# A change to a kernel

A Trainium2 kernel in Tile for eight cores. Each change is traced through the code before it is run; then its result is given, and at the end why.

## The inputs

From the reference program:

~~~python
D_MODEL = 1024
BATCH = 1
SEQ = 512
DEPTH = 1
CHUNK = 64
Q_BLOCK = 128
FOX_HEADS = 8
FOX_HEAD_DIM = 64
FOX_WIDTH = FOX_HEADS * FOX_HEAD_DIM
MLSTM_HEADS = 4
MLSTM_INNER = D_MODEL
MLSTM_V_DIM = MLSTM_INNER // MLSTM_HEADS
MLSTM_QK_DIM = MLSTM_V_DIM // 2
CONV_WIDTH = 4
D_FF = -(-(8 * D_MODEL) // (3 * 256)) * 256
FOX_FORGET_BIAS = 3.0
MLSTM_FORGET_BIAS = 3.0
LN_EPS = 1e-5
IN_SPLITS = (FOX_WIDTH, FOX_WIDTH, FOX_WIDTH, FOX_HEADS,
             MLSTM_INNER, MLSTM_INNER, MLSTM_HEADS, MLSTM_HEADS, MLSTM_INNER,
             D_MODEL, D_MODEL)
D_IN = sum(IN_SPLITS)
kernel_name = "hybrid_fox_mlstm_adaln_deepnorm_block"
_first_inputs = setup_float32
_narrow_inputs = setup_float32
~~~

The reference program's inputs, by name, type and shape, before any split over the cores:

~~~text
x: bfloat16 [1, 512, 1024]
c: bfloat16 [1, 1024]
w_ada: bfloat16 [1, 1024, 6144]
b_ada: bfloat16 [1, 6144]
w_in: bfloat16 [1, 1024, 6672]
b_in: bfloat16 [1, 6672]
conv_w: bfloat16 [1, 4, 1024]
conv_b: bfloat16 [1, 1024]
w_mq: bfloat16 [1, 4, 256, 128]
w_mk: bfloat16 [1, 4, 256, 128]
mh_norm_g: bfloat16 [1, 1024]
w_pa: bfloat16 [1, 512, 1024]
w_pb: bfloat16 [1, 1024, 1024]
w_out: bfloat16 [1, 1024, 1024]
ln1_g: bfloat16 [1, 1024]
ln1_b: bfloat16 [1, 1024]
w_ffn_in: bfloat16 [1, 1024, 5632]
w_ffn_down: bfloat16 [1, 2816, 1024]
ln2_g: bfloat16 [1, 1024]
ln2_b: bfloat16 [1, 1024]
~~~

## The kernel

This version passes the check below. Parts that the changes do not touch are left out, as marked.

~~~python
from concourse import mybir
import concourse.bass as bass
from concourse.libnrt import PhysicalAddress, get_dma_mask_from_physical, logical_to_physical_core_id
from concourse.kernels.custom_comms.operand import DstId, remote_transfer
BF = mybir.dt.bfloat16
F32 = mybir.dt.float32
AF = mybir.ActivationFunctionType
OP = mybir.AluOpType
AX = mybir.AxisListType
ET = mybir.EngineType
G = [list(range(8))]
ALPHA = 2.0 ** 0.25
EPS = 1e-5
C_FQ, C_FK, C_FV, C_FF = 0, 512, 1024, 1536
C_MU, C_MV, C_MI, C_MF, C_MO = 1544, 2568, 3592, 3596, 3600
C_GA, C_GB = 4624, 5648
def input_shard_spec():
    a = ("core_a", "core_b", "hbm")
    h = ("core_a", "core_b")
    return {
# ... lines 21 to 28 stand in the diff
        "w_pa": (None, None, a),
        "w_ffn_down": (None, a, None),
    }
def kernel(tc, ins, outs):
    nc = tc.nc
    SP, ACT, DVE, PE, PL = nc.sync, nc.scalar, nc.vector, nc.tensor, nc.gpsimd
    ds = bass.ds
    with tc.sbuf_pool(name="sb", bufs=1) as p, tc.psum_pool(name="ps", bufs=1) as pp:
        def T(name, shape, dt=BF, tag=None):
            return p.tile(shape, dt, name=name, tag=tag or name)
        def B(name, dt=F32):
            return pp.tile([128, 512], dt, name=name, tag="b", bufs=8)
        def after(inst, on):
# ... lines 42 to 54 stand in the diff
        oall = T("oall", [128, 2, 8, 256])
# ... lines 56 to 64 stand in the diff
                i = names.index(nm)
# ... lines 66 to 94 stand in the diff
            PL.memset(ident[:], 0.0)
            PL.affine_select(out=ident[:], in_=ident[:], compare_op=OP.not_equal, fill=1.0, base=0,
                             pattern=[[-1, 128]], channel_multiplier=1)
            identf = T("identf", [128, 128], F32)
            PL.memset(identf[:], 0.0)
            PL.affine_select(out=identf[:], in_=identf[:], compare_op=OP.not_equal, fill=1.0, base=0,
# ... lines 101 to 103 left out
            PL.memset(wn[:, :, 192:194], 0.0)
            warm = T("warm", [1, 1], F32)
            DVE.memset(warm[:], 0.0)
            nhalf = T("nhalf", [128, 4], F32)
            DVE.memset(nhalf[:], -0.5)
            onesf = T("onesf", [128, 128], F32)
            DVE.memset(onesf[:], 1.0)
            zeros = T("zeros", [128, 512])
# ... lines 112 to 119 stand in the diff
            DVE.memset(self_[:], 0.0)
            rows = T("rows", [40, 128])
            DVE.memset(rows[:], 0.0)
# ... lines 123 to 145 stand in the diff
                for i, src in enumerate(srcs):
                    DVE.bn_stats(st[:, 6 * i:6 * i + 6], src)
                DVE.tensor_copy(st[0:64, w:2 * w], st[64:128, 0:w])
                DVE.tensor_copy(st[64:128, w:2 * w], st[0:64, 0:w])
                mv = T("mv" + nm, [128, 2], F32)
# ... lines 151 to 159 stand in the diff
            ACT.activation(sc_th[:], cT[:], AF.Tanh, scale=0.5)
            cs1 = T("cs1", [128, 1], F32)
# ... lines 162 to 169 stand in the diff
                for j in range(n):
                    PE.matmul(ps[:, j:j + 1], lhsT=wada[:, 128 * (lo + j):128 * (lo + j + 1)], rhs=cs[:],
                              start=True, stop=True)
                part = T(f"modp{lo}", [128, n], F32)
                ACT.copy(part[:], ps[:, 0:n])
                return part
            def mod_sum(lo, n, allp):
                mod = T(f"mod{lo}", [128, n], F32)
                DVE.tensor_reduce(mod[:], allp[:].rearrange("p r f -> p f r"), axis=AX.X, op=OP.add)
                DVE.tensor_tensor(out=mod[:], in0=mod[:], in1=badaT[:, lo:lo + n], op=OP.add)
                return mod
            def norm_gather(src, mv, rs, nm, names2, mid=None):
# ... lines 182 to 187 left out
                for i, (lo, hi) in enumerate(((0, 128), (128, 512))):
                    ps = B("psT" + nm, BF)
                    for j in range(lo, hi, 128):
                        PE.transpose(ps[:, j - lo:j - lo + 128], n_[:, j:j + 128], ident[:])
                    last = (ACT.copy if i else DVE.tensor_copy)(nT[:, lo:hi], ps[:, 0:hi - lo])
                    if i == 0 and mid:
                        mid()
                    waits.append(exch(names2[i], nT[:, lo:hi], **AG))
                return waits, last
            psb = B("psbada")
            PE.matmul(psb[:, 0:48], lhsT=bada[:], rhs=ident[0:48, 0:48], start=True, stop=True)
            ACT.copy(badaT[:], psb[:, 0:48])
# ... lines 200 to 205 stand in the diff
            w_h[1]()
            tri = T("tri", [128, 128])
            PL.memset(tri[:], 1.0)
            PL.affine_select(out=tri[:], in_=tri[:], compare_op=OP.is_ge, fill=0.0, base=0,
                             pattern=[[1, 128]], channel_multiplier=-1)
            maskneg = T("maskneg", [128, 128])
            PL.memset(maskneg[:], 0.0)
            PL.affine_select(out=maskneg[:], in_=maskneg[:], compare_op=OP.is_ge, fill=-1e30, base=0,
                             pattern=[[-1, 128]], channel_multiplier=1)
            qaug = T("qaug", [128, 512])
            PL.memset(qaug[64:128, :], 1.0)
            wqk = oall[:, 0, :, 0:128]
# ... lines 218 to 332 stand in the diff
                      start=True, stop=False, skip_group_check=True)
            for q in range(2):
                for s_ in (1, 2, 3):
                    PE.matmul(nF[:, :, s_:4], lhsT=ones[:, 0:128], rhs=nh[:, q, :, 0:4 - s_], start=False,
# ... lines 337 to 349 stand in the diff
            DVE.tensor_copy(nFs[:], psC[:, 4:8])
            psr = B("psrow")
# ... lines 352 to 408 stand in the diff
                ps = psS[i] = B("psS")
                w = 128 * (i + 1)
                PE.matmul(ps[:, w - 128:w], lhsT=ident[:], rhs=maskneg[:], start=True, stop=False, skip_group_check=True)
                PE.matmul(ps[:, 0:w], lhsT=qaug[:, 128 * i:w], rhs=kaug[:, 0:w], start=False, stop=True,
                          skip_group_check=True)
            nm = T("nm", [128, 4], F32)
            sm = T("sm", [128, 4], F32)
            rc = T("rc", [128, 4], F32)
            def fox_max(i):
                DVE.tensor_reduce(nm[:, i:i + 1], psS[i][:, 0:128 * (i + 1)], axis=AX.X, op=OP.max, negate=True)
# ... lines 419 to 425 left out
            def nat_mm(t):
                psns[t] = B(f"psnat{t}")
                PE.matmul(psns[t][:, 0:NW], lhsT=ones[:, 0:128], rhs=brn[:, 0:NW], start=True, stop=False)
                for k in range(8):
                    PE.matmul(psns[t][:, 0:NW], lhsT=hT[:, k, 128 * t:128 * t + 128], rhs=wn[:, k, :],
                              start=False, stop=k == 7)
            W = [T(f"W{j}", [128, 512 - 128 * j]) for j in range(4)]
            psST = [None] * 4
            def st_mm(j):
                w = 512 - 128 * j
                ps = B("psST")
                PE.matmul(ps[:, 0:w], lhsT=mkT[:, 128 * j:128 * j + 128], rhs=mqT[:, 128 * j:512], start=True, stop=True)
# ... lines 438 to 448 stand in the diff
            fox_exp(3)
            nat_mm(1)
            fox_S(2)
            ACT.copy(nat[:, 1, :], psns[1][:, 0:194])
            fox_max(2)
            fox_exp(2)
            nat_mm(2)
            fox_S(1)
            ACT.copy(nat[:, 2, :], psns[2][:, 0:194])
# ... lines 458 to 461 left out
            ACT.copy(nat[:, 3, :], psns[3][:, 0:194])
            fox_max(0)
            DVE.tensor_reduce(ecol[:], mdg[:], axis=AX.X, op=OP.add)
            DVE.tensor_tensor(out=ecol[:], in0=nFs[:], in1=ecol[:], op=OP.subtract)
# ... lines 466 to 469 left out
            psN, psD = B("psN"), B("psD")
            for i in range(4):
                for j in range(i + 1):
# ... lines 473 to 485 stand in the diff
                w = 512 - 128 * j
                for i in range(j, 4):
                    PE.transpose(ps[:, 128 * (i - j):128 * (i - j) + 128], P[i][:, 128 * j:128 * j + 128], ident[:])
                (ACT.copy if j % 2 == 0 else DVE.tensor_copy)(PT[j][:], ps[:, 0:w])
            rden = T("rden", [128, 4], F32)
            rd2 = T("rd2", [128, 4], F32)
            DVE.scalar_tensor_tensor(out=rden[:], in0=psD[:, 0:4], scalar=-1.0, in1=ecol[:], op0=OP.mult, op1=OP.max)
            DVE.tensor_tensor(out=rden[:], in0=psD[:, 0:4], in1=rden[:], op=OP.max)
            for i in (1, 0):
# ... lines 495 to 500 stand in the diff
                for k in range(8):
                    PE.matmul(psmo[:, 128 * t:128 * t + 128], lhsT=hT[:, k, 128 * t:128 * t + 128], rhs=wmo[:, k, :],
                              start=False, stop=k == 7)
            mth = T("mth", [128, 512])
            ACT.activation(mth[:], psmo[:], AF.Tanh, scale=0.5)
            w_hs()
            hb = T("hb", [128, 2], F32)
            DVE.tensor_scalar(out=hb[:], in0=bcol[:, 2:4], scalar1=0.5, scalar2=None, op0=OP.mult)
            ghalf = T("ghalf", [128, 128])
            DVE.tensor_scalar(out=ghalf[:], in0=mhg[:], scalar1=0.5, scalar2=None, op0=OP.mult)
            gth = [T("gth0", [128, 512]), T("gth1", [128, 512])]
            def gate_mm(gi, wg):
                ps = B("psg")
                for k in range(8):
                    PE.matmul(ps[:], lhsT=wg[:, k, :], rhs=hT[:, k, :], start=k == 0, stop=k == 7)
                ACT.activation(gth[gi][:], ps[:], AF.Tanh, scale=0.5, bias=hb[:, gi:gi + 1])
            gs = T("gs", [128, 4, 128])
            def gs_op(t):
                DVE.scalar_tensor_tensor(out=gs[:, t, :], in0=mth[:, 128 * t:128 * t + 128], scalar=1.0, in1=ghalf[:],
# ... lines 520 to 525 stand in the diff
                    PE.matmul(psO[0:64, 128 * i:128 * i + 128], lhsT=nat[:, j, 128:192],
# ... lines 527 to 569 stand in the diff
            for b_ in range(4):
                PE.matmul(psya[:], lhsT=wpa[:, b_, :], rhs=atta[:, b_, :], start=b_ == 0, stop=b_ == 3)
# ... lines 572 to 577 stand in the diff
            wo = T("wo", [128, 8, 1024])
            wov = ins["w_out"][0].rearrange("(k p) f -> p k f", p=128)
            def halves(name, src):
                t_ = T(name, [128, 512])
                for hh in range(2):
                    SP.dma_start(out=t_[64 * hh:64 * hh + 64, :],
                                 in_=src[0:1, 512 * hh:512 * hh + 512].broadcast_to([64, 512]))
                return t_
            for q in range(4):
                d_ = SP.dma_start(out=wo[:, 2 * q:2 * q + 2, :], in_=wov[:, 2 * q:2 * q + 2, :])
                if q == 0:
                    after(d_, n_ready)
                if q == 2:
                    after(d_, hm_ready)
            l1g = halves("l1g", ins["ln1_g"])
            l1b = halves("l1b", ins["ln1_b"])
            SP.dma_start(out=wada[:, 3072:6144], in_=ins["w_ada"][0][:, 3072:6144])
            wf = T("wf", [128, 8, 704])
            wfv = ins["w_ffn_in"][0].rearrange("(k p) f -> p k f", p=128)
            SP.dma_start(out=wf[:, :, 0:352], in_=wfv[:, :, ds(pid * 352, 352)])
            SP.dma_start(out=wf[:, :, 352:704], in_=wfv[:, :, ds(pid * 352 + 2816, 352)])
            wd = T("wd", [128, 3, 1024], tag="D")
# ... lines 600 to 618 stand in the diff
                    for k in range(4):
                        PE.matmul(ps[:, 128 * k:128 * k + 128],
                                  lhsT=gcol[:, 4 * q + k:4 * q + k + 1].to_broadcast([128, 128]), rhs=ident[:],
                                  start=True, stop=True)
                    ACT.copy(out[:, 512 * q:512 * q + 512], ps[:])
            for hf in range(2):
                for r in range(4):
                    for k in range(8):
                        rr = 4 * hf + r
                        PE.matmul(psy[hf][:, 64 * r:64 * r + 64], lhsT=wpb[:, k, 128 * rr:128 * rr + 128],
                                  rhs=hma[:, k, :], start=k == 0, stop=k == 7)
# ... lines 630 to 677 left out
            warmup(13)
            pso = [B("pso0"), B("pso1")]
            for q in range(2):
                for a_ in range(2):
                    PE.matmul(pso[q][:, 0:256], lhsT=al[:, a_, :], rhs=x1[:, 256 * q:256 * q + 256], start=a_ == 0,
# ... lines 683 to 688 stand in the diff
            l2g = halves("l2g", ins["ln2_g"])
            l2b = halves("l2b", ins["ln2_b"])
            DVE.tensor_scalar(out=badaT[:, 32:40], in0=badaT[:, 32:40], scalar1=1.0, scalar2=None, op0=OP.add)
            mod3 = mod_sum(24, 24, moda3)
            g2h = T("g2h", [128, 8])
            DVE.tensor_copy(g2h[:], mod3[:, 16:24])
            g2bc = T("g2bc", [128, 1024])
            bcast_row(g2h, g2bc)
# ... lines 697 to 703 stand in the diff
                i_ = h2A[0][:, :, 0, h, :] if j == 0 else h2A[1][:, :, j - 1, h, :]
                DVE.tensor_scalar(out=hT2[:, k, :].rearrange("p (t r q) -> p r t q", t=4, r=8),
                                  in0=i_.rearrange("p r (t q) -> p r t q", t=4),
                                  scalar1=mod3[:, 8 + k:9 + k], scalar2=mod3[:, k:k + 1], op0=OP.mult, op1=OP.add)
# ... lines 708 to 711 left out
            for k in range(3):
                m = MS[k][1]
                DVE.tensor_tensor(out=wd[0:m, k, :], in0=wd[0:m, k, :], in1=g2bc[0:m, :], op=OP.mult)
# ... lines 715 to 733 left out
            def down_mm(ps, c, tp, ks):
                for k in ks:
                    for t in (2 * tp, 2 * tp + 1):
                        m = MS[k][1]
                        PE.matmul(ps[:, 256 * (t % 2):256 * (t % 2) + 256], lhsT=hid[0:m, k, 128 * t:128 * t + 128],
                                  rhs=wd[0:m, k, 256 * c:256 * c + 256], start=k == 0 and t % 2 == 0, stop=k == 2,
                                  skip_group_check=True)
            CS = ((0, 0), (1, 0), (0, 1), (1, 1))
            for c, (hf, q) in enumerate(CS):
# ... lines 743 to 747 left out
                for tp in range(2):
                    down_mm(pss[tp], cw, tp, (2,) if c == 0 else (0, 1, 2))
                    (ACT.copy if tp else DVE.tensor_copy)(part[:, c, 2 * tp:2 * tp + 2, :].rearrange("p t f -> p (t f)"),
                                                          pss[tp][:])
                r_waits.append(exch(f"r{c}", part[:, c], rearrange="R (S q) t f -> S (R q) t f", sizes={"S": 8}))
            for w_ in r_waits:
                w_()
            for c, (hf, q) in enumerate(CS):
                for t in range(4):
                    PE.matmul(pso[q][64 * hf:64 * hf + 64, 0:256], lhsT=rsel[:, 64 * t:64 * t + 64], rhs=recv[:, c, t, :],
# ... lines 758 to 775 stand in the diff
                (SP if hf else ACT).dma_start(out=ov[:, :, 512 * hf + 256 * i:512 * hf + 256 * i + 256],
                                              in_=oall[64 * hf:64 * hf + 64, i])
~~~

## The check

Each version is built for the chip and then run in the instruction-level simulator with its race detector on. The run must end, and the outputs must be finite and agree with the reference within bounds. A version can fail by a data race, a semaphore race, a deadlock, NaN or inf, wrong values, a read of memory that it has not written, or a refusal by the build. The simulator fills memory that was never written with NaN and refuses most reads of bytes that still belong to an earlier tile. Tile gives a tile its slot at its first write; tiles of one tag take their slots in the order in which the code first writes them, while other ready work may be reordered; a deadlock over slots is found when the kernel is built.

## Change 1, to the kernel above

~~~diff
--- before.py
+++ after.py
@@ -21,8 +21,8 @@
         "x": (None, a, None),
         "c": (None, a),
         "w_ada": (None, a, None),
-        "conv_w": (None, None, h),
-        "conv_b": (None, h),
+        "conv_w": (None, None, a),
+        "conv_b": (None, a),
         "w_mq": (None, h, None, None),
         "w_mk": (None, h, None, None),
         "mh_norm_g": (None, a),
@@ -42,13 +42,14 @@
             tc.add_manual_dep(inst.ins, on.ins.name,
                               mybir.DependencyInfo(mybir.DependencyClass.Sync, mybir.DependencyReason.DATA),
                               reason="load behind an exchange")
+        ux = T("ux", [128, 512])
         moda1 = T("moda1", [128, 8, 16], F32)
         moda2 = T("moda2", [128, 8, 8], F32)
         moda3 = T("moda3", [128, 8, 24], F32)
         hA = [T(f"hA{i}", [128, 8, n, 2, 64]) for i, n in ((0, 1), (1, 3))]
         gA = [T(f"gA{i}", [128, 8, 64]) for i in range(2)]
         atta = T("atta", [128, 4, 512])
-        hsa = T("hsa", [128, 8, 8], F32)
+        hsa = T("hsa", [128, 2, 24], F32)
         hma = T("hma", [128, 8, 64])
         h2A = [T(f"h2A{i}", [128, 8, n, 2, 64]) for i, n in ((0, 1), (1, 3))]
         recv = T("recv", [128, 4, 4, 256])
@@ -56,9 +57,9 @@
         def fl(t):
             return t[:].rearrange("p r j h t -> p r (j h t)")
         rdst = [recv[:, c] for c in range(4)]
-        names = ["moda1", "h0", "h1", "ga", "gb", "att", "hs", "hm", "moda2", "moda3", "h20", "h21", "r0", "r1", "r2", "r3", "o0", "o1"]
-        dests = [moda1[:], fl(hA[0]), fl(hA[1]), gA[0][:], gA[1][:], atta[:], hsa[:], hma[:], moda2[:], moda3[:],
-                 fl(h2A[0]), fl(h2A[1])] + rdst + [oall[:, 0], oall[:, 1]]
+        names = ["moda1", "h0", "h1", "ga", "gb", "att", "hs", "hm", "moda2", "moda3", "h20", "h21", "r0", "r1", "r2", "r3", "o0", "o1", "u"]
+        dests = [moda1[:], fl(hA[0]), fl(hA[1]), gA[0][:], gA[1][:], atta[:], hsa[:, 1], hma[:], moda2[:], moda3[:],
+                 fl(h2A[0]), fl(h2A[1])] + rdst + [oall[:, 0], oall[:, 1], ux[:]]
         with tc.collective(replica_groups=G, shared_outs=dests, sems=len(dests)) as cc, \
                 tc.manual_schedule(engines={ET.PE, ET.Activation, ET.DVE, ET.SP, ET.Pool}):
             def exch(nm, src, **kw):
@@ -66,29 +67,41 @@
                 d = dests[i]
                 inc = cc.remote_dma_broadcast_einops(d, src, remote_sem=cc.sems[i], **kw)
                 return lambda: cc.wait_inc(cc.sems[i], inc, acquire=[d])
+            def pair_send(nm, src):
+                i = names.index(nm)
+                for arm in tc.SwitchCoreId([ET.Pool]):
+                    phys = logical_to_physical_core_id(arm.logical ^ 1, arm.node_id_4, trn_type="TRN2")
+                    mask = get_dma_mask_from_physical(arm.pa.phys, phys)
+                    assert mask == 0xFFFF
+                    cc.remote_dma_fused([remote_transfer(
+                        dst_ids=[DstId(rid=arm.pa.rid, pnc=PhysicalAddress.from_phys(phys).pnc)],
+                        dma_engine_mask=mask, remote_sem=cc.sems[i].sem, src=src, dst=dests[i])])
+                return lambda: cc.wait_inc(cc.sems[i], 16, acquire=[dests[i]])
             AG = dict(repeat="R p f -> S p R f")
             TOK = dict(rearrange="R p (S t) -> S p R t", sizes={"S": 8})
             xo = T("xo", [128, 512])
             SP.dma_start(out=xo[0:64, :], in_=ins["x"][0][:, 0:512])
             ACT.dma_start(out=xo[64:128, :], in_=ins["x"][0][:, 512:1024])
             cT = T("cT", [128, 1])
-            SP.dma_start(out=cT[:], in_=ins["c"][0].rearrange("(p o) -> p o", o=1))
+            ACT.dma_start(out=cT[:], in_=ins["c"][0].rearrange("(p o) -> p o", o=1))
+            pid = SP.partition_id()
+            hd = pid // 2
             wada = T("wada", [128, 6144])
             SP.dma_start(out=wada[:, 0:2048], in_=ins["w_ada"][0][:, 0:2048])
+            win = ins["w_in"][0].rearrange("(k p) f -> p k f", p=128)
+            wmu = T("wmu", [128, 8, 128], tag="D")
+            SP.dma_start(out=wmu[:], in_=win[:, :, ds(pid * 128 + C_MU, 128)])
             bada = T("bada", [48, 128])
             SP.dma_start(out=bada[:], in_=ins["b_ada"][0].rearrange("(j p) -> j p", p=128))
             brow = T("brow", [1, 6672], tag="C")
             SP.dma_start(out=brow[:], in_=ins["b_in"][:, :])
-            win = ins["w_in"][0].rearrange("(k p) f -> p k f", p=128)
             wg16 = T("wg16", [128, 8, 16])
             SP.dma_start(out=wg16[:, :, 0:8], in_=win[:, :, C_FF:C_FF + 8])
             SP.dma_start(out=wg16[:, :, 8:16], in_=win[:, :, C_MI:C_MI + 8])
-            pid = SP.partition_id()
-            hd = pid // 2
-            wmu = T("wmu", [128, 8, 256], tag="D")
-            SP.dma_start(out=wmu[:], in_=win[:, :, ds(hd * 256 + C_MU, 256)])
-            cwr = T("cwr", [8, 128])
-            cbr = T("cbr", [1, 256])
+            cwr = T("cwr", [4, 128])
+            SP.dma_start(out=cwr[:], in_=ins["conv_w"][0])
+            cbr = T("cbr", [1, 128])
+            SP.dma_start(out=cbr[:], in_=ins["conv_b"][:, :])
             ones = T("ones", [128, 512])
             DVE.memset(ones[:], 1.0)
             ident = T("ident", [128, 128])
@@ -112,8 +125,8 @@
             DVE.memset(zeros[:], 0.0)
             epsc = T("epsc", [128, 1], F32)
             DVE.memset(epsc[:], EPS)
-            mu = T("mu", [128, 2, 516])
-            DVE.memset(mu[:, :, 0:3], 0.0)
+            mu = T("mu", [128, 516])
+            DVE.memset(mu[:, 0:3], 0.0)
             gpad = T("gpad", [128, 8], F32)
             DVE.memset(gpad[:], 0.0)
             self_ = T("self", [40, 4, 128])
@@ -123,23 +136,25 @@
             brn = T("brn", [128, 338])
             DVE.memset(brn[:], 0.0)
             DVE.memset(brn[0:1, 192:193], 1.0)
-            hcb = T("hcb", [128, 256])
+            hcb = T("hcb", [128, 128])
             DVE.memset(hcb[:], 0.0)
             vpid = DVE.partition_id()
             vhd = vpid // 2
-            def warmup(n, w=512):
-                ps = B("pswarm")
+            psw = B("pswarm")
+            def warmup(n, ps=None):
+                ps = ps or B("pswarm")
                 for _ in range(n):
-                    PE.matmul(ps[:, 0:w], lhsT=ones[:, 0:128], rhs=ones[:, 0:w], start=True, stop=True)
-            warmup(9)
-            DVE.tensor_copy(self_[:, :, 64], ident[0:40, 0:4])
-            DVE.tensor_copy(self_[:, :, 96], ident[0:40, 32:36])
+                    PE.matmul(ps[:], lhsT=ones[:, 0:128], rhs=ones[:], start=True, stop=True)
+            warmup(9, psw)
             rsel = T("rsel", [128, 320])
             rq = T("rq", [128, 16], F32)
             sela = T("sela", [40, 4, 128])
             selc = T("selc", [40, 4])
-            DVE.tensor_tensor(out=selc[:], in0=ident[0:40, 4:8], in1=ident[0:40, 36:40], op=OP.add)
-            DVE.tensor_copy(sela[:], selc[:].unsqueeze(2).to_broadcast([40, 4, 128]))
+            def sel_ops():
+                DVE.tensor_copy(self_[:, :, 64], ident[0:40, 0:4])
+                DVE.tensor_copy(self_[:, :, 96], ident[0:40, 32:36])
+                DVE.tensor_tensor(out=selc[:], in0=ident[0:40, 4:8], in1=ident[0:40, 36:40], op=OP.add)
+                DVE.tensor_copy(sela[:], selc[:].unsqueeze(2).to_broadcast([40, 4, 128]))
             def ln_stats(srcs, nm):
                 w = 6 * len(srcs)
                 st = T("st" + nm, [128, 2 * w], F32)
@@ -151,9 +166,9 @@
                 DVE.bn_aggr(mv[:], st[:])
                 return mv
             mvx = ln_stats([xo[:]], "x")
+            rsx = T("rsx", [128, 1], F32)
             vex = T("vex", [128, 1], F32)
             DVE.tensor_scalar(out=vex[:], in0=mvx[:, 1:2], scalar1=EPS, scalar2=None, op0=OP.add)
-            rsx = T("rsx", [128, 1], F32)
             PL.tensor_tensor(out=rsx[:], in0=vex[:], in1=nhalf[:, 0:1], op=OP.pow)
             ACT.activation(warm[:], warm[:], AF.Tanh)
             sc_th = T("sc_th", [128, 1], F32)
@@ -162,8 +177,6 @@
             ACT.activation(cs1[:], sc_th[:], AF.Copy, scale=0.5, bias=0.5)
             cs = T("cs", [128, 1])
             ACT.activation(cs[:], cT[:], AF.Copy, scale=cs1[:])
-            ACT.dma_start(out=cwr[:], in_=ins["conv_w"][0].rearrange("j (m p) -> (j m) p", p=128))
-            ACT.dma_start(out=cbr[:], in_=ins["conv_b"][:, :])
             badaT = T("badaT", [128, 48], F32)
             def mod_mm(lo, n):
                 ps = B("psm")
@@ -200,6 +213,8 @@
             part1 = mod_mm(0, 16)
             w_mod1 = exch("moda1", part1[:], **AG)
             w_h, h_ready = norm_gather(xo, mvx, rsx, "h", ("h0", "h1"))
+            sel_ops()
+            warmup(3, psw)
             ACT.activation(warm[:], warm[:], AF.Softplus)
             w_mod1()
             w_h[0]()
@@ -218,115 +233,90 @@
             after(SP.dma_start(out=wqk[:, :, 0:64], in_=win[:, :, ds(pid * 64 + C_FQ, 64)]), h_ready)
             SP.dma_start(out=wqk[:, :, 64:128], in_=win[:, :, ds(pid * 64 + C_FK, 64)])
             wmq = T("wmq", [128, 2, 128])
-            SP.dma_start(out=wmq[:], in_=ins["w_mq"][0, 0].rearrange("(k p) f -> p k f", p=128))
             wmk = T("wmk", [128, 2, 128])
-            SP.dma_start(out=wmk[:], in_=ins["w_mk"][0, 0].rearrange("(k p) f -> p k f", p=128))
+            own, other = (pid % 2) * 128, ((pid + 1) % 2) * 128
+            for w_, nm in ((wmk, "w_mk"), (wmq, "w_mq")):
+                SP.dma_start(out=w_[:, 0, :], in_=ins[nm][0, 0][ds(own, 128), :])
+                SP.dma_start(out=w_[:, 1, :], in_=ins[nm][0, 0][ds(other, 128), :])
             SP.dma_start(out=wn[:, :, 0:128], in_=win[:, :, ds(pid * 128 + C_MV, 128)])
             SP.dma_start(out=wn[:, :, 128:192], in_=win[:, :, ds(pid * 64 + C_FV, 64)])
             wmo = oall[:, 0, :, 128:256]
             SP.dma_start(out=wmo[:], in_=win[:, :, ds(pid * 128 + C_MO, 128)])
-            SP.dma_start(out=wada[:, 2048:3072], in_=ins["w_ada"][0][:, 2048:3072])
-            wga = oall[:, 1, :, 0:128]
-            SP.dma_start(out=wga[:], in_=win[:, :, ds(pid * 128 + C_GA, 128)])
-            wgb = oall[:, 1, :, 128:256]
-            SP.dma_start(out=wgb[:], in_=win[:, :, ds(pid * 128 + C_GB, 128)])
-            mhg = T("mhg", [128, 128])
-            SP.dma_start(out=mhg[:], in_=ins["mh_norm_g"][0:1, :].broadcast_to([128, 128]))
-            wpa = T("wpa", [128, 4, 128])
-            for r in range(8):
-                SP.dma_start(out=wpa[16 * r:16 * r + 16, :, :],
-                             in_=ins["w_pa"][0][64 * r:64 * r + 64, :].rearrange("(b a) f -> a b f", a=16))
-            wpb = T("wpb", [128, 8, 1024])
-            wpv = ins["w_pb"][0].rearrange("(k p) f -> p k f", p=128)
-            d_wpb = [SP.dma_start(out=wpb[:, 2 * q:2 * q + 2, :], in_=wpv[:, 2 * q:2 * q + 2, :]) for q in range(4)]
             def rsel_ops():
                 DVE.memset(rsel[:], 0.0)
                 DVE.tensor_reduce(rq[:], ident[:].rearrange("p (r q) -> p q r", q=16), axis=AX.X, op=OP.add)
                 DVE.tensor_copy(rsel[:].rearrange("p (t z) -> p t z", z=80)[:, :, 0:16],
                                 rq[:].unsqueeze(1).to_broadcast([128, 4, 16]))
             ppid = PE.partition_id()
-            phd = ppid // 2
             psc = B("psbias")
             def bcolmm(col, off, n=128):
                 PE.matmul(psc[0:n, col:col + 1], lhsT=brow[0:1, ds(off, n)], rhs=ones[0:1, 0:1], start=True, stop=True)
-            warmup(4)
-            bcolmm(0, phd * 256 + C_MU)
-            bcolmm(1, phd * 256 + (C_MU + 128))
+            bcolmm(0, ppid * 128 + C_MU)
             bcolmm(2, ppid * 128 + C_GA)
             bcolmm(3, ppid * 128 + C_GB)
             bcolmm(12, ppid * 64 + C_FQ, 64)
             bcolmm(13, ppid * 64 + C_FK, 64)
-            PE.matmul(psc[:, 4:12], lhsT=cwr[:], rhs=ident[0:8, 0:8], start=True, stop=True)
-            warmup(2)
+            PE.matmul(psc[:, 4:8], lhsT=cwr[:], rhs=ident[0:4, 0:4], start=True, stop=True)
+            warmup(4, psw)
             DVE.tensor_scalar(out=badaT[:, 8:16], in0=badaT[:, 8:16], scalar1=1.0, scalar2=None, op0=OP.add)
             DVE.tensor_copy(brn[0:1, 194:202], brow[:, C_FF:C_FF + 8])
             DVE.tensor_copy(brn[0:1, 202:210], brow[:, C_MI:C_MI + 8])
-            DVE.tensor_copy(brn[0:1, 0:128], brow[:, ds(vpid * 128 + C_MV, 128)])
-            DVE.tensor_copy(brn[0:1, 128:192], brow[:, ds(vpid * 64 + C_FV, 64)])
-            DVE.tensor_copy(brn[0:1, 210:338], brow[:, ds(vpid * 128 + C_MO, 128)])
             DVE.tensor_scalar(out=hcb[0:1, :], in0=cbr[:], scalar1=0.5, scalar2=None, op0=OP.mult)
             mod1 = mod_sum(0, 16, moda1)
-            bcol = T("bcol", [128, 12], F32)
+            bcol = T("bcol", [128, 8], F32)
             bq = T("bq", [128, 1], F32)
             bk = T("bk", [128, 1], F32)
-            def bias_ops():
-                DVE.tensor_copy(bcol[:], psc[:, 0:12])
-                DVE.tensor_scalar(out=bq[0:64, :], in0=psc[0:64, 12:13], scalar1=0.125, scalar2=None, op0=OP.mult)
-                DVE.tensor_copy(bk[64:128, :], psc[0:64, 13:14])
             hT = T("hT", [128, 8, 512], tag="hT")
+            KO = (0, 4, 1, 2, 5, 3, 7, 6)
             def modulate(k):
                 o_ = hT[:, k, :].rearrange("p (r t) -> p r t", r=8)
                 j, h = k % 4, k // 4
                 i_ = hA[0][:, :, 0, h, :] if j == 0 else hA[1][:, :, j - 1, h, :]
-                if k in (4, 6):
+                if k in (4, 5, 6):
                     ACT.activation(o_, i_, AF.Identity, scale=mod1[:, 8 + k:9 + k], bias=mod1[:, k:k + 1])
                 else:
                     DVE.tensor_scalar(out=o_, in0=i_, scalar1=mod1[:, 8 + k:9 + k], scalar2=mod1[:, k:k + 1],
                                       op0=OP.mult, op1=OP.add)
-            for k in (0, 4):
+            cdiag = T("cdiag", [128, 4, 128])
+            modulate(0)
+            modulate(4)
+            DVE.tensor_copy(bcol[:], psc[:, 0:8])
+            DVE.tensor_scalar(out=bq[0:64, :], in0=psc[0:64, 12:13], scalar1=0.125, scalar2=None, op0=OP.mult)
+            DVE.tensor_copy(bk[64:128, :], psc[0:64, 13:14])
+            for j in range(4):
+                DVE.tensor_scalar(out=cdiag[:, j, :], in0=ident[:], scalar1=bcol[:, 4 + j:5 + j], scalar2=0.5,
+                                  op0=OP.mult, op1=OP.mult)
+            for k in KO[2:]:
                 modulate(k)
-            bias_ops()
-            cdiag = T("cdiag", [128, 8, 128])
-            def cdiag_op(j, m):
-                DVE.tensor_scalar(out=cdiag[:, 2 * j + m, :], in0=ident[:], scalar1=bcol[:, 4 + 2 * j + m:5 + 2 * j + m],
-                                  scalar2=0.5, op0=OP.mult, op1=OP.mult)
-            cdiag_op(0, 0)
-            cdiag_op(1, 0)
-            cdiag_op(2, 0)
-            cdiag_op(3, 0)
-            for k in (1, 5, 2, 6, 3, 7):
-                modulate(k)
-            psmu = [B("psmu0"), B("psmu1")]
-            def mu_mm(m, kh):
-                for k in ((0, 4) if kh == 0 else (1, 5, 2, 6, 3, 7)):
-                    PE.matmul(psmu[m][:], lhsT=wmu[:, k, 128 * m:128 * m + 128], rhs=hT[:, k, :],
-                              start=k == 0, stop=k == 7)
-            mu_mm(0, 0)
-            mu_mm(1, 0)
-            mu_mm(0, 1)
-            psg = B("psg16")
+            psmu, psg = B("psmu"), B("psg16")
             for t in range(4):
-                PE.matmul(psg[:, 16 * t:16 * t + 16], lhsT=ones[:, 0:128], rhs=brn[:, 194:210], start=True, stop=False)
-                for k in range(8):
+                PE.matmul(psg[:, 16 * t:16 * t + 16], lhsT=ones[:, 0:128], rhs=brn[:, 194:210], start=t == 0, stop=False,
+                          skip_group_check=True)
+            for i, k in enumerate(KO):
+                PE.matmul(psmu[:], lhsT=wmu[:, k, :], rhs=hT[:, k, :], start=i == 0, stop=i == 7)
+                for t in range(4):
                     PE.matmul(psg[:, 16 * t:16 * t + 16], lhsT=hT[:, k, 128 * t:128 * t + 128], rhs=wg16[:, k, :],
-                              start=False, stop=k == 7)
-            mu_mm(1, 1)
+                              start=False, stop=i == 7, skip_group_check=True)
             g16 = T("g16", [128, 4, 16], F32)
             DVE.tensor_copy(g16[:].rearrange("p t g -> p (t g)"), psg[:, 0:64])
             gsel = T("gsel", [128, 2, 4], F32)
             DVE.tensor_copy(gsel[:, 0, :].unsqueeze(2), g16[:, :, ds(vpid, 1)])
             DVE.tensor_copy(gsel[:, 1, :].unsqueeze(2), g16[:, :, ds(vhd + 12, 1)])
             nls = T("nls", [128, 2, 4], F32)
+            ACT.activation(mu[:, 3:515], psmu[:], AF.Identity, bias=bcol[:, 0:1])
             ACT.activation(nls[:], gsel[:], AF.Softplus, scale=-1.0)
             ACT.activation(warm[:], warm[:], AF.Exp)
             DVE.tensor_copy(gpad[:, 4:8].unsqueeze(2), g16[:, :, ds(vhd + 8, 1)])
-            DVE.tensor_scalar(out=mu[:, 0, 3:515], in0=psmu[0][:], scalar1=bcol[:, 0:1], scalar2=None, op0=OP.add)
             nh = T("nh", [128, 2, 2, 4])
             DVE.tensor_copy(nh[:, 0], nls[:])
             DVE.tensor_tensor(out=nh[:, 1], in0=nls[:], in1=nh[:, 0], op=OP.subtract)
-            ACT.activation(mu[:, 1, 3:515], psmu[1][:], AF.Identity, bias=bcol[:, 1:2])
-            for j in range(4):
-                cdiag_op(j, 1)
+            uo = T("uo", [128, 512])
+            pscv = B("pscv")
+            PE.matmul(pscv[:], lhsT=hcb[:], rhs=ones[:], start=True, stop=False)
+            def conv_mm(j):
+                PE.matmul(pscv[:], lhsT=cdiag[:, j, :], rhs=mu[:, j:j + 512], start=False, stop=j == 3)
+            conv_mm(0)
+            conv_mm(1)
             psC = B("psC")
             nF = psC[:, 0:8].rearrange("p (g t) -> p g t", g=2)
             PE.matmul(psC[:, 0:8], lhsT=tri[:], rhs=nh[:, 0].rearrange("p g t -> p (g t)"),
@@ -337,13 +327,8 @@
                               stop=False, skip_group_check=True)
             PE.matmul(psC[:, 0:8], lhsT=tri[:], rhs=nh[:, 1].rearrange("p g t -> p (g t)"),
                       start=False, stop=True, skip_group_check=True)
-            u = T("u", [128, 2, 512])
-            pscv = [B("pscv0"), B("pscv1")]
-            def conv_mm(m):
-                PE.matmul(pscv[m][:], lhsT=hcb[:, 128 * m:128 * m + 128], rhs=ones[:], start=True, stop=False)
-                for j in range(4):
-                    PE.matmul(pscv[m][:], lhsT=cdiag[:, 2 * j + m, :], rhs=mu[:, m, j:j + 512], start=False, stop=j == 3)
-            conv_mm(0)
+            conv_mm(2)
+            conv_mm(3)
             aF = T("aF", [128, 8], F32)
             DVE.tensor_tensor(out=aF[:], in0=psC[:, 0:8], in1=gpad[:], op=OP.add)
             nFs = T("nFs", [128, 4], F32)
@@ -352,57 +337,74 @@
             PE.transpose(psr[0:8, 0:128], aF[:], identf[:])
             DVE.tensor_copy(rows[0:8, :], psr[0:8, 0:128])
             DVE.tensor_tensor(out=rows[32:40, :], in0=psr[0:8, 0:128], in1=rows[0:8, :], op=OP.subtract)
-            conv_mm(1)
+            th = T("cth0", [128, 512])
+            ACT.activation(th[:], pscv[:], AF.Tanh)
+            u_ready = DVE.scalar_tensor_tensor(out=uo[:], in0=th[:], scalar=1.0, in1=pscv[:], op0=OP.add, op1=OP.mult)
+            w_u = pair_send("u", uo[:])
+            psqk = B("psqk")
+            def qk_mm(k):
+                PE.matmul(psqk[:], lhsT=wqk[:, k, :], rhs=hT[:, k, :], start=k == 0, stop=k == 7)
+            for k in range(2):
+                qk_mm(k)
             psA = B("psA")
             for i in range(4):
                 PE.matmul(psA[:, 128 * i:128 * i + 128], lhsT=sela[:, i, :], rhs=rows[:], start=True, stop=True)
             psF = B("psF")
             for i in range(4):
                 PE.matmul(psF[:, 128 * i:128 * i + 128], lhsT=self_[:, i, :], rhs=rows[:], start=True, stop=True)
-            th = [T("cth0", [128, 512]), T("cth1", [128, 512])]
+            for k in range(2, 8):
+                qk_mm(k)
             Mb = T("Mb", [128, 512], F32, tag="taff")
             kaug = T("kaug", [128, 512])
-            ACT.activation(th[0][:], pscv[0][:], AF.Tanh)
-            DVE.scalar_tensor_tensor(out=u[:, 0, :], in0=th[0][:], scalar=1.0, in1=pscv[0][:], op0=OP.add, op1=OP.mult)
-            ACT.activation(th[1][:], pscv[1][:], AF.Tanh)
-            DVE.scalar_tensor_tensor(out=u[:, 1, :], in0=th[1][:], scalar=1.0, in1=pscv[1][:], op0=OP.add, op1=OP.mult)
+            ACT.copy(kaug[64:128, :], psF[64:128, :])
             DVE.tensor_tensor_scan(Mb[:], psA[:], zeros[:], 0.0, OP.max, OP.max)
-            ACT.copy(kaug[64:128, :], psF[64:128, :])
-            mqT = T("mqT", [128, 512])
-            mkT = T("mkT", [128, 512])
-            psmq, psmk = B("psmq"), B("psmk")
-            psqk = B("psqk")
-            part2 = mod_mm(16, 8)
-            w_m2 = exch("moda2", part2[:], **AG)
-            def mqk_mm(m):
-                PE.matmul(psmk[:], lhsT=wmk[:, m, :], rhs=u[:, m, :], start=m == 0, stop=m == 1)
-                PE.matmul(psmq[:], lhsT=wmq[:, m, :], rhs=u[:, m, :], start=m == 0, stop=m == 1)
-            w_m2()
-            def qk_mm(k):
-                PE.matmul(psqk[:], lhsT=wqk[:, k, :], rhs=hT[:, k, :], start=k == 0, stop=k == 7)
-            for k in range(4):
-                qk_mm(k)
-            mqk_mm(0)
-            mqk_mm(1)
-            for k in range(4, 8):
-                qk_mm(k)
+            after(SP.dma_start(out=wada[:, 2048:3072], in_=ins["w_ada"][0][:, 2048:3072]), u_ready)
+            wga = oall[:, 1, :, 0:128]
+            SP.dma_start(out=wga[:], in_=win[:, :, ds(pid * 128 + C_GA, 128)])
+            wgb = oall[:, 1, :, 128:256]
+            SP.dma_start(out=wgb[:], in_=win[:, :, ds(pid * 128 + C_GB, 128)])
+            mhg = T("mhg", [128, 128])
+            SP.dma_start(out=mhg[:], in_=ins["mh_norm_g"][0:1, :].broadcast_to([128, 128]))
+            wpa = T("wpa", [128, 4, 128])
+            SP.dma_start(out=wpa[:], in_=ins["w_pa"][0].rearrange("(p b) f -> p b f", b=4))
+            wpb = T("wpb", [128, 8, 1024])
+            wpv = ins["w_pb"][0].rearrange("(k p) f -> p k f", p=128)
+            def wpb_load(q):
+                return SP.dma_start(out=wpb[:, 2 * q:2 * q + 2, :], in_=wpv[:, 2 * q:2 * q + 2, :])
+            wpb_load(0)
+            wpb_load(1)
             ecol = T("ecol", [128, 4], F32)
             E = [T(f"E{j}", [128, 512 - 128 * j]) for j in range(4)]
             def e_op(j):
                 ACT.activation(E[j][:], Mb[:, 128 * j:512], AF.Exp, scale=-1.0, bias=aF[:, 4 + j:5 + j])
                 PL.affine_select(out=E[j][:, 0:128], in_=E[j][:, 0:128], compare_op=OP.is_ge, fill=0.0, base=0,
                                  pattern=[[1, 128]], channel_multiplier=-1)
-            ACT.activation(mqT[:], psmq[:], AF.Copy, scale=128.0 ** -0.5)
-            DVE.tensor_copy(mkT[:], psmk[:])
+            mqT = T("mqT", [128, 512])
+            mkT = T("mkT", [128, 512])
+            psmk, psmq = B("psmk"), B("psmq")
+            def mqk_mm(m, u_):
+                PE.matmul(psmk[:], lhsT=wmk[:, m, :], rhs=u_[:], start=m == 0, stop=m == 1)
+                PE.matmul(psmq[:], lhsT=wmq[:, m, :], rhs=u_[:], start=m == 0, stop=m == 1)
+            mqk_mm(0, uo)
+            w_u()
             e_op(0)
             ACT.activation(qaug[0:64, :], psqk[0:64, :], AF.Identity, scale=0.125, bias=bq[0:64, :])
+            DVE.tensor_copy(brn[0:1, 0:128], brow[:, ds(vpid * 128 + C_MV, 128)])
+            DVE.tensor_copy(brn[0:1, 128:192], brow[:, ds(vpid * 64 + C_FV, 64)])
+            DVE.tensor_copy(brn[0:1, 210:338], brow[:, ds(vpid * 128 + C_MO, 128)])
             DVE.tensor_scalar(out=kaug[0:64, :], in0=psqk[64:128, :], scalar1=bk[64:128, :], scalar2=None, op0=OP.add)
+            mqk_mm(1, ux)
+            DVE.tensor_copy(mkT[:], psmk[:])
+            ACT.activation(mqT[:], psmq[:], AF.Copy, scale=128.0 ** -0.5)
             e_op(1)
             e_op(2)
             e_op(3)
             mdg = T("mdg", [128, 4, 128], F32)
             PL.tensor_tensor(out=mdg[:], in0=Mb[:].rearrange("p (i t) -> p i t", i=4),
                              in1=identf[:].unsqueeze(1).to_broadcast([128, 4, 128]), op=OP.mult)
+            part2 = mod_mm(16, 8)
+            w_m2 = exch("moda2", part2[:], **AG)
+            w_m2()
             P = [T(f"P{i}", [128, 128 * (i + 1)]) for i in range(4)]
             psS = [None] * 4
             def fox_S(i):
@@ -438,11 +440,11 @@
                 psST[j] = ps
             def w_op(j):
                 DVE.tensor_tensor(out=W[j][:], in0=psST[j][:, 0:512 - 128 * j], in1=E[j][:], op=OP.mult)
+            nat_mm(0)
             for j in range(4):
                 st_mm(j)
             for j in range(4):
                 w_op(j)
-            nat_mm(0)
             fox_S(3)
             ACT.copy(nat[:, 0, :], psns[0][:, 0:194])
             fox_max(3)
@@ -473,13 +475,11 @@
                     wj = W[j][:, 128 * (i - j):128 * (i - j) + 128]
                     PE.matmul(psN[:, 128 * i:128 * i + 128], lhsT=wj, rhs=nat[:, j, 0:128], start=j == 0, stop=j == i)
                     PE.matmul(psD[:, i:i + 1], lhsT=wj, rhs=nat[:, j, 192:193], start=j == 0, stop=j == i)
-            hst = T("hst", [128, 4, 6], F32)
-            hmv = T("hmv", [128, 4, 2], F32)
             for i in range(4):
-                DVE.bn_stats(hst[:, i, :], psN[:, 128 * i:128 * i + 128])
-            for i in range(4):
-                n_ready = DVE.bn_aggr(hmv[:, i, :], hst[:, i, :])
-            w_hs = exch("hs", hmv[:].rearrange("p a b -> p (a b)"), **AG)
+                n_ready = DVE.bn_stats(hsa[:, 0, 6 * i:6 * i + 6], psN[:, 128 * i:128 * i + 128])
+            w_hs = pair_send("hs", hsa[:, 0])
+            after(wpb_load(2), n_ready)
+            wpb_load(3)
             PT = [T(f"PT{j}", [128, 512 - 128 * j]) for j in range(4)]
             def pt_op(j):
                 ps = B("psPT", BF)
@@ -495,6 +495,9 @@
                 fox_norm(i)
             DVE.reciprocal(rden[:], rden[:])
             DVE.tensor_tensor(out=rd2[:], in0=rden[:], in1=rden[:], op=OP.mult)
+            mod2 = mod_sum(16, 8, moda2)
+            g1h = T("g1h", [128, 8])
+            DVE.tensor_scalar(out=g1h[:], in0=mod2[:], scalar1=0.5, scalar2=None, op0=OP.mult)
             psmo = B("psmo")
             for t in range(4):
                 PE.matmul(psmo[:, 128 * t:128 * t + 128], lhsT=ones[:, 0:128], rhs=brn[:, 210:338], start=True, stop=False)
@@ -520,6 +523,24 @@
                                          op0=OP.add, op1=OP.mult)
             for j in (3, 2, 1, 0):
                 pt_op(j)
+            g1bc = T("g1bc", [128, 512], F32)
+            xa = T("xa", [128, 512], F32)
+            psgb = B("psgb")
+            for hf in range(2):
+                for k in range(4):
+                    PE.matmul(psgb[64 * hf:64 * hf + 64, 128 * k:128 * k + 128],
+                              lhsT=g1h[:, 4 * hf + k:4 * hf + k + 1].to_broadcast([128, 64]), rhs=ident[:],
+                              start=True, stop=True)
+            ACT.copy(g1bc[:], psgb[:])
+            gate_mm(0, wga)
+            hmv = T("hmv", [128, 4, 2], F32)
+            for i in range(4):
+                DVE.bn_aggr(hmv[:, i, :], hsa[:, :, 6 * i:6 * i + 6])
+            hvar = T("hvar", [128, 4], F32)
+            DVE.tensor_tensor(out=hvar[:], in0=hmv[:, :, 1], in1=rd2[:], op=OP.mult)
+            hrs = T("hrs", [128, 4], F32)
+            DVE.tensor_scalar(out=hvar[:], in0=hvar[:], scalar1=EPS, scalar2=None, op0=OP.add)
+            PL.tensor_tensor(out=hrs[:], in0=hvar[:], in1=nhalf[:], op=OP.pow)
             psO = B("psO")
             for i in range(4):
                 for j in range(i + 1):
@@ -527,43 +548,25 @@
                               rhs=PT[j][:, 128 * (i - j):128 * (i - j) + 128], start=j == 0, stop=j == i)
             attT = T("attT", [64, 512])
             att_ready = ACT.copy(attT[:], psO[0:64, :])
-            w_att = exch("att", attT[:], repeat="R (b a) f -> S (R a) b f", sizes={"a": 16})
-            hp = hsa[:, ds(vhd * 2, 2), :].rearrange("p r (a b) -> p r a b", b=2)
-            h4 = T("h4", [128, 2, 4, 2], F32)
-            DVE.tensor_copy(h4[:], hp)
-            hs2 = T("hs2", [128, 4, 2], F32)
-            DVE.tensor_tensor(out=hs2[:], in0=h4[:, 0], in1=h4[:, 1], op=OP.add)
-            hdf = T("hdf", [128, 4], F32)
-            DVE.tensor_tensor(out=hdf[:], in0=h4[:, 0, :, 0], in1=h4[:, 1, :, 0], op=OP.subtract)
-            hmean = T("hmean", [128, 4], F32)
-            DVE.tensor_scalar(out=hmean[:], in0=hs2[:, :, 0], scalar1=0.5, scalar2=None, op0=OP.mult)
-            DVE.scalar_tensor_tensor(out=hdf[:], in0=hdf[:], scalar=0.25, in1=hdf[:], op0=OP.mult, op1=OP.mult)
-            hvar = T("hvar", [128, 4], F32)
-            DVE.scalar_tensor_tensor(out=hvar[:], in0=hs2[:, :, 1], scalar=0.5, in1=hdf[:], op0=OP.mult, op1=OP.add)
-            DVE.tensor_tensor(out=hvar[:], in0=hvar[:], in1=rd2[:], op=OP.mult)
-            hve = T("hve", [128, 4], F32)
-            DVE.tensor_scalar(out=hve[:], in0=hvar[:], scalar1=EPS, scalar2=None, op0=OP.add)
-            hrs = T("hrs", [128, 4], F32)
-            PL.tensor_tensor(out=hrs[:], in0=hve[:], in1=nhalf[:], op=OP.pow)
+            w_att = exch("att", attT[:], repeat="R (a b) f -> S (R a) b f", sizes={"a": 16})
             hn = T("hn", [128, 4, 128])
             hmT = T("hmT", [128, 512])
             for t in range(4):
                 gs_op(t)
             for t in range(4):
-                DVE.scalar_tensor_tensor(out=hn[:, t, :], in0=psN[:, 128 * t:128 * t + 128], scalar=hmean[:, t:t + 1],
+                DVE.scalar_tensor_tensor(out=hn[:, t, :], in0=psN[:, 128 * t:128 * t + 128], scalar=hmv[:, t, 0:1],
                                          in1=gs[:, t, :], op0=OP.subtract, op1=OP.mult)
-            gate_mm(1, wgb)
             hfac = T("hfac", [128, 4], F32)
             DVE.tensor_tensor(out=hfac[:], in0=hrs[:], in1=rden[:], op=OP.mult)
-            psh = B("psh", BF)
+            psh = [B("psh0", BF), B("psh1", BF)]
             for t in range(4):
                 DVE.tensor_scalar(out=hn[:, t, :], in0=hn[:, t, :], scalar1=hfac[:, t:t + 1], scalar2=None, op0=OP.mult)
-                PE.transpose(psh[:, 128 * t:128 * t + 128], hn[:, t, :], ident[:])
-            DVE.tensor_copy(hmT[:, 0:256], psh[:, 0:256])
-            hm_ready = ACT.copy(hmT[:, 256:512], psh[:, 256:512])
+                PE.transpose(psh[t // 2][:, 128 * (t % 2):128 * (t % 2) + 128], hn[:, t, :], ident[:])
+            ACT.copy(hmT[:, 0:256], psh[0][:, 0:256])
+            hm_ready = DVE.tensor_copy(hmT[:, 256:512], psh[1][:, 0:256])
             w_hm = exch("hm", hmT[:], **TOK)
             w_att()
-            gate_mm(0, wga)
+            gate_mm(1, wgb)
             w_gb = exch("gb", gth[1][:], **TOK)
             ACT.activation(warm[:], epsc[0:1, :], AF.Sqrt)
             psya = B("psya")
@@ -572,6 +575,7 @@
             yaf = T("yaf", [128, 512])
             DVE.scalar_tensor_tensor(out=yaf[:], in0=gth[0][:], scalar=1.0, in1=psya[:], op0=OP.add, op1=OP.mult)
             w_ga = exch("ga", yaf[:], **TOK)
+            DVE.tensor_scalar(out=xa[:], in0=xo[:], scalar1=ALPHA, scalar2=None, op0=OP.mult)
             w_hm()
             w_gb()
             w_ga()
@@ -600,19 +604,6 @@
             psy = [B("psyb0"), B("psyb1")]
             yb = T("yb", [128, 512])
             y = T("y", [128, 8, 64])
-            mod2 = mod_sum(16, 8, moda2)
-            g1h = T("g1h", [128, 8])
-            DVE.tensor_scalar(out=g1h[:], in0=mod2[:], scalar1=0.5, scalar2=None, op0=OP.mult)
-            g1bc = T("g1bc", [128, 512], F32)
-            psgb = B("psgb")
-            for hf in range(2):
-                for k in range(4):
-                    PE.matmul(psgb[64 * hf:64 * hf + 64, 128 * k:128 * k + 128],
-                              lhsT=g1h[:, 4 * hf + k:4 * hf + k + 1].to_broadcast([128, 64]), rhs=ident[:],
-                              start=True, stop=True)
-            ACT.copy(g1bc[:], psgb[:])
-            xa = T("xa", [128, 512], F32)
-            DVE.tensor_scalar(out=xa[:], in0=xo[:], scalar1=ALPHA, scalar2=None, op0=OP.mult)
             def bcast_row(gcol, out):
                 for q in range(2):
                     ps = B("psgb")
@@ -683,6 +674,7 @@
                               stop=False, skip_group_check=True)
             warmup(4)
             w_h2, h2_ready = norm_gather(x1, mv1, rs1, "h2", ("h20", "h21"))
+            warmup(4)
             after(SP.dma_start(out=wd[:, 0:2, :],
                                in_=ins["w_ffn_down"][0][0:256, :].rearrange("(k p) f -> p k f", p=128)), h2_ready)
             SP.dma_start(out=wd[0:96, 2, :], in_=ins["w_ffn_down"][0][256:352, :])
@@ -697,7 +689,6 @@
             ACT.activation(warm[:], warm[:], AF.Silu)
             w_h2[0]()
             w_h2[1]()
-            warmup(3)
             hT2 = T("hT2", [128, 8, 512], tag="hT")
             def modulate2(k):
                 j, h = k % 4, k // 4
@@ -758,18 +749,19 @@
                               start=False, stop=t == 3, skip_group_check=True)
             ob = T("ob", [128, 2, 256])
             ln_affine([pso[0][:, 0:256], pso[1][:, 0:256]], l2g, l2b, "z2", [ob[:, 0], ob[:, 1]])
-            for i in range(2):
-                osem = cc.sems[names.index(f"o{i}")]
-                for arm in tc.SwitchCoreId([ET.Pool]):
-                    base = arm.logical - arm.logical % 8
-                    phys = [logical_to_physical_core_id(base + r, arm.node_id_4, trn_type="TRN2") for r in range(8)]
+            osem = [cc.sems[names.index(f"o{i}")] for i in range(2)]
+            for arm in tc.SwitchCoreId([ET.Pool]):
+                base = arm.logical - arm.logical % 8
+                phys = [logical_to_physical_core_id(base + r, arm.node_id_4, trn_type="TRN2") for r in range(8)]
+                for i in range(2):
                     cc.remote_dma_fused([remote_transfer(
                         dst_ids=[DstId(rid=arm.pa.rid, pnc=PhysicalAddress.from_phys(phys[0]).pnc)],
                         dma_engine_mask=get_dma_mask_from_physical(arm.pa.phys, phys[0]),
-                        remote_sem=osem.sem, src=ob[:, i], dst=oall[:, i, arm.logical % 8, :])])
-                    if arm.logical % 8 == 0:
-                        inc = sum(bin(get_dma_mask_from_physical(ph, phys[0])).count("1") for ph in phys)
-                        cc.wait_inc(osem, inc, acquire=[oall[:, i]])
+                        remote_sem=osem[i].sem, src=ob[:, i], dst=oall[:, i, arm.logical % 8, :])])
+                if arm.logical % 8 == 0:
+                    inc = sum(bin(get_dma_mask_from_physical(ph, phys[0])).count("1") for ph in phys)
+                    for i in range(2):
+                        cc.wait_inc(osem[i], inc, acquire=[oall[:, i]])
         ov = outs[0][0].rearrange("(r t) f -> t r f", r=8)
         for i in range(2):
             for hf in range(2):
~~~

### Trace

1. The hunks in order:
- Specs: `conv_w` and `conv_b` go from `h` to `a`, so 256 channels become 128.
- Buffers: `ux` is new, `hsa` becomes [128, 2, 24], and a "u" entry joins `names` and `dests`.
- `pair_send` is new: a Pool switch, mask 0xFFFF, wait 16.
- Loads: `wmu` [128, 8, 128], `cwr` [4, 128], `cbr` [1, 128]; `cT` moves to the ACT queue.
- `mu` and `hcb` are halved; `psw` is one shared warm-up bank; `sel_ops` is deferred.
- `wmq` and `wmk` are split into own and other rows; the later weight loads move down.
- Bias bank `psc`: `bcolmm(1, ...)` is dropped, conv columns shrink to 4:8, `bcol` becomes [128, 8].
- `psmu` and `psg` loops are interleaved over `KO`; convolution goes to one bank `pscv`; `uo` is sent to the pair core.
- q/k matmuls, `mqk_mm`, the mod2 exchange and `nat_mm(0)` move.
- Head statistics go pairwise through `hsa`; `g1bc`, `xa` and the gates move.
- `wpa` and the att exchange change row order; `psh` becomes two banks.
- The output sends share one switch, and warm-ups move.

2. Channel split. Does each core's half match its weight rows? `wmu` loads columns `pid * 128 + C_MU`. For pid 5 these are channels 640..767, which is head 2, second half. `own = (pid % 2) * 128` = 128 selects rows 128..255 of head 2, and `other` = ((6) % 2) * 128 = 0. `uo` meets `wmk[:, 0]` and `ux` meets `wmk[:, 1]`. The peer is logical 4, which owns rows 0..127. For pid 0, own is 0 and other is 128, and the peer is 1. The sum over both halves is the full contraction, so values agree.

3. Exchange "u". `w_u = pair_send("u", uo[:])` follows the write of `uo`, and `ux` has no writer except the peer. The wait is `cc.wait_inc(cc.sems[i], 16, acquire=[dests[i]])`. The mask asserted is 0xFFFF, with 16 set bits, the same popcount rule the output path uses. `w_u()` stands before `mqk_mm(1, ux)`. Each core sends before it waits, so the pair has no cycle. Each entry has its own semaphore, and "u" is appended at index 18, leaving older indices unmoved.

4. Exchange "hs". Local `bn_stats` writes `hsa[:, 0, 6 * i:6 * i + 6]`, i = 0..3, covering columns 0..23. The remote write lands in `hsa[:, 1]`, disjoint bytes. The retained `w_hs()` after `mth` precedes `bn_aggr(hmv[:, i, :], hsa[:, :, 6 * i:6 * i + 6])`. Aggregating two equal groups gives the 256-wide mean and variance, which the removed arithmetic formed by hand. Both reads have writers.

5. Att and `wpa`. The exchange now puts row 4a + b of core R at partition 16R + a, block b. `w_pa` is read as "(p b)", so p = 16R + a, b holds row 64R + 4a + b. For R = 1, a = 3, b = 2 both give row 78. The layouts agree.

6. `psg` accumulation in one bank. Only t = 0 has `start=True`; the other three t write disjoint columns with no start. The Trainium skill's PSUM page says a first matmul clears the bits of the whole bank and later ones onto clear bits overwrite. The four bias matmuls all come before any k, so 16t..16t+15 start clean, and eight additions follow in each. `psmu` is another tile, so its own start does not touch that bank.

7. Bias bank, column by column. Which columns of `psc` are written? The helper writes `psc[0:n, col:col + 1]`. Calls now are 0, 2, 3 on 128 partitions, and 12 and 13 on 64. The conv matmul is `PE.matmul(psc[:, 4:8], lhsT=cwr[:], rhs=ident[0:4, 0:4], ...)`, with output [128, 4]. Written on all partitions: 0, 2, 3, 4, 5, 6, 7. Column 1 was formerly filled by `bcolmm(1, phd * 256 + (C_MU + 128))`, which the diff removes.

8. Who reads column 1? `DVE.tensor_copy(bcol[:], psc[:, 0:8])` reads columns 0 to 7, column 1 included, on 128 partitions. The old copy of `psc[:, 0:12]` read only columns that were written: 0..3 by `bcolmm` and 4..11 by the conv matmul. Could another instruction fill it? `psc` is its own tile from `B("psbias")`, and the warm-up after the conv matmul goes to `psw`. A matmul's `start=True` clears bits over the bank, not data, so it fills nothing. Column 1 is therefore either never-written PSUM or bytes left by an earlier tile in that bank. Both are failures by the stated check.

9. Does the value matter later? Users of `bcol` are `bcol[:, 0:1]`, `bcol[:, 2:4]` and `bcol[:, 4 + j:5 + j]`. None takes column 1, so an output would not carry it. The read itself still happens, on every core, once, early in the program.

10. PSUM slots. Up to the bias bank the printed tiles are `psw`, `psbada`, `psm`, two `psT` and `psc`, six of eight slots. `psw` is last written before `psmu` and `psg` begin, so the seventh and eighth tiles fit and later ones find `psw` free. Later, `psgb`, `psg` and `psO` come while `psN` is held; each is evacuated promptly. No slot cycle shows.

11. Moved work. `sel_ops()` still precedes the `psA` and `psF` matmuls. `mod2` comes after `w_m2()`. `brn[0:1, 0:192]` and `210:338` are written before `nat_mm(0)` and the `psmo` matmuls; the earlier psg matmuls read only 194:210, which were written in time. Convolution reads `mu[:, j:j + 512]`, up to column 514, and columns 0..514 are written. `gth[0]` is ready before `yaf`. These close.

12. Space. `ux` and `uo` together replace `u`; `cdiag`, `mu` and `cth1` shrink or vanish, so SBUF does not press. The output sends wait only on the leader, after both sends are issued, and the two semaphores stay separate.

13. Weighing. The printed lines leave one certain defect: the eight-column copy takes a column that no instruction of this version writes into that tile. It occurs on every schedule and before the pair exchanges. The remaining doubt is whether the simulator objects to a value that goes no further. The forecast is a refused read of unwritten PSUM at the `bcol` copy.

Verdict before the run: it reads memory that it has not written, or goes out of bounds (chance of passing: 14 in 100).

### Result

The version read memory that it had not written, or went out of bounds.

~~~text
concourse.bass_interp.WorkerFailure: Worker process crashed during simulation: 2 (exit code 1), 4 (exit code 1), 5 (exit code 1), 6 (exit code 1), 7 (exit code 1), 8 (exit code 1)
Worker 2 raised RuntimeError: Attempt to read data for psum tensor psbias_284 (id: 6) accessed memory that's partially uninitialized
(The other workers' errors are in this exception's `raised`, and on stderr.)
~~~

## Trying a fix

Steps 7 and 8 found it: tensor psbias_284 in the message is `B("psbias")`, `psc`, and column 1 is its unwritten part under `psc[:, 0:8]`. No reader needs that column, so a repair has to copy column 0 and columns 2 to 7 only.

~~~diff
--- before.py
+++ after.py
@@ -281,5 +281,6 @@
             modulate(0)
             modulate(4)
-            DVE.tensor_copy(bcol[:], psc[:, 0:8])
+            DVE.tensor_copy(bcol[:, 0:1], psc[:, 0:1])
+            DVE.tensor_copy(bcol[:, 2:8], psc[:, 2:8])
             DVE.tensor_scalar(out=bq[0:64, :], in0=psc[0:64, 12:13], scalar1=0.125, scalar2=None, op0=OP.mult)
             DVE.tensor_copy(bk[64:128, :], psc[0:64, 13:14])
~~~

Each copy now reads only columns that a bias or convolution matmul wrote on all 128 partitions. Column 1 of `bcol` stays unwritten, but the printed readers take only 0, 2:4 and 4 to 7. The copy adds one DVE instruction and no tile. The remaining risk is a second fault behind the early stop, in the pair exchanges or in the two-group `bn_aggr`; the printed code shows none. Chance of passing: 83 in 100.

The patched version passed the check.

The run confirms that both copies read written columns and that no further fault stops the check; the patched version was not run on a chip. The patch cures the fault: the read of column 1 is gone. It gives up no part of the change and costs one more DVE instruction. A `bcolmm(1, ...)` call would also fill the column, with a matmul whose result nothing uses.

## Why change 1 failed

The rule, from the check and borne out by the message, is that every element a `tensor_copy` reads must have been written, whether or not its value is used later.

In the passing kernel the copied range 0:12 was full: `bcolmm` wrote 0 to 3 and the eight-row conv matmul wrote 4 to 11.

Only the checker objects. The Trainium skill's PSUM page says old data stays readable, and `bcol` column 1 has no consumer in the failing version. A chip would copy a stale value that nothing uses (not run).

The trace in hindsight. Steps 7 and 8 decided it. Step 9 rightly found that column 1 is never consumed. The result settles the doubt in step 13: the simulator objects even to a value that goes no further.

Two side remarks take a declaration for a wait. Step 3, "Each core sends before it waits", and step 12, "The output sends wait only on the leader": `cc.wait_inc` by default executes nothing and holds no engine. Later accesses to `ux`, or to `oall[:, i]`, wait for the count. Both conclusions stand.

Index 18, row 78 and column 514 recount correctly. The value of `NW` is not printed, but step 11's order for `nat_mm(0)` does not rest on it: by then every column of `brn` has been written. The trace named no second fault, and the patched version showed none.

To carry over. When a change removes one of several writes that together fill a tile, as the small matmuls here fill a PSUM tile, list the elements still written and compare them with every slice read from that tile, even elements whose copied value has no later user.
